# A change to a kernel

A Trainium2 kernel in Tile. Each change is traced through the code before it is run; then its result is given, and at the end why.

## The inputs

From the reference program:

~~~python
D_MODEL = 1024
BATCH = 1
SEQ = 512
DEPTH = 1
HEAD_DIM = 64
FOX_HEADS = 8
FOX_WIDTH = FOX_HEADS * HEAD_DIM
DIFF_HEADS = 4
DIFF_QK_WIDTH = DIFF_HEADS * 2 * HEAD_DIM
DIFF_V_DIM = 2 * HEAD_DIM
DIFF_V_WIDTH = DIFF_HEADS * DIFF_V_DIM
IN_WIDTH = 3 * FOX_WIDTH + FOX_HEADS + 2 * DIFF_QK_WIDTH + DIFF_V_WIDTH + 2 * D_MODEL
MEM_LEN = 256
CROSS_HEADS = 4
CROSS_WIDTH = CROSS_HEADS * HEAD_DIM
N_GROUPS = 4
EXPERTS_PER_GROUP = 8
N_EXPERTS = N_GROUPS * EXPERTS_PER_GROUP
TOP_K = 2
D_FF_EXPERT = 512
MOE_BLOCK = 256
Q_BLOCK = 128
ROPE_THETA = 10000.0
NORM_EPS = 1e-6
SUBLN_EPS = 1e-5
FGATE_BIAS_INIT = 3.0
kernel_name = 'hybrid_fox_diffattn_hmoe_block'
~~~

The reference program's inputs, by name, type and shape:

~~~text
x: float32 [1, 512, 1024]
mem: float32 [1, 256, 1024]
positions: int32 [1, 512]
g_mix: float32 [1, 1024]
w_in: float32 [1, 1024, 5128]
b_fgate: float32 [1, 8]
w_branch_a: float32 [1, 512, 1024]
w_branch_b: float32 [1, 512, 1024]
w_out: float32 [1, 1024, 1024]
lambda_q1: float32 [1, 64]
lambda_k1: float32 [1, 64]
lambda_q2: float32 [1, 64]
lambda_k2: float32 [1, 64]
g_diff_sub: float32 [1, 128]
g_cross: float32 [1, 1024]
g_mem: float32 [1, 1024]
w_cq: float32 [1, 1024, 256]
w_ckv: float32 [1, 1024, 512]
w_co: float32 [1, 256, 1024]
g_ffn: float32 [1, 1024]
w_group: float32 [1, 1024, 4]
b_group: float32 [1, 4]
w_expert: float32 [1, 1024, 32]
b_expert: float32 [1, 32]
w_exp_gate: float32 [1, 32, 1024, 512]
w_exp_up: float32 [1, 32, 1024, 512]
w_exp_down: float32 [1, 32, 512, 1024]
g_final: float32 [1024]
~~~

## The kernel

This version passes the check below. Parts that the changes do not touch are left out, as marked.

~~~python
import math
from contextlib import ExitStack
from fractions import Fraction
import concourse.bass as bass
import concourse.tile as tile
from concourse import mybir
from concourse.bass import ds
from concourse._compat import with_exitstack
F32 = mybir.dt.float32
F32R = mybir.dt.float32r
BF = mybir.dt.bfloat16
I32 = mybir.dt.int32
AF = mybir.ActivationFunctionType
OP = mybir.AluOpType
AX = mybir.AxisListType
P = 128
D = 1024
S = 512
NT = S // P
KD = D // P
MEM = 256
NE = 32
CAP = 64
QUAD = 4
NEG = -1.0e30
# ... lines 26 to 35 stand in the diff
def tile_hybrid_block(
    ctx: ExitStack,
    tc: tile.TileContext,
    x, mem, positions, g_mix, w_in, b_fgate, w_branch_a, w_branch_b, w_out,
    lambda_q1, lambda_k1, lambda_q2, lambda_k2, g_diff_sub, g_cross, g_mem,
    w_cq, w_ckv, w_co, g_ffn, w_group, b_group, w_expert, b_expert,
    w_exp_gate, w_exp_up, w_exp_down, g_final, inv_freq, out,
):
    nc = tc.nc
    V, A, PE, G = nc.vector, nc.scalar, nc.tensor, nc.gpsimd
    cp = ctx.enter_context(tc.tile_pool(name="cp", bufs=1))
    pgp = ctx.enter_context(tc.tile_pool(name="pgp", bufs=NPG))
    ps = ctx.enter_context(tc.tile_pool(name="ps", bufs=1, space=bass.MemoryType.PSUM))
    ctx.enter_context(tc.manual_schedule())
    wstack, cstack = ExitStack(), ExitStack()
    c2 = cstack.enter_context(tc.tile_pool(name="c2", bufs=1, side="right"))
    c1 = wstack.enter_context(tc.tile_pool(name="c1", bufs=1))
    wk = wstack.enter_context(tc.tile_pool(name="wk", bufs=2))
    def page(shape, dt, name):
        return pgp.tile(list(shape), dt, name=name, tag="pg")
    bufs = {"w": 7, "pt": 5, "xn": 3, "tiny": 32, "ld": NLD}
    def work(shape, dt, name, tag="w"):
        return wk.tile(list(shape), dt, name=name, tag=tag, bufs=bufs[tag])
    def half(shape, dt, name):
        return work(shape, dt, name, "pt")
    def big(name, shape=(P, D), dt=F32, tag="xn"):
        return work(shape, dt, name, tag)
    def tiny(shape, name, dt=F32):
        return work(shape, dt, name, "tiny")
    def bank(name, tag):
        return ps.tile([P, 512], F32, name=name, tag=tag, bufs={"a": 2, "s": 4, "y": 2}[tag])
# ... lines 67 to 70 left out
    X = [page([P, 2, D], F32, f"x{i}") for i in range(2)]
    def xt(t):
        return X[t // 2][:, t % 2]
    def gvec(src, name, tag="xn"):
        t = big(name, tag=tag)
        nc.sync.dma_start(t, bcast(src, D))
        return t
    A.preload_act_table_set("natural_log_exp_and_others")
    for j in range(2):
        nc.sync.dma_start(xt(0)[:, 512 * j:512 * j + 512], xv[:, 0, 512 * j:512 * j + 512])
    gb = gvec(g_mix, "gb_mix")
    class Stream:
        def __init__(self):
            self.spec, self.raw, self.hl = [], {}, {}
# ... lines 85 to 87 left out
            self.scale, self.new, self.land, self.ahead = {}, {}, {}, {}
        def add(self, src, k, n):
            self.spec.append((src, k, n))
            return len(self.spec) - 1
        def load(self, upto):
            while self.loaded < min(upto, 2 * len(self.spec), self.done + self.ahead.get(self.loaded // 2, NLD)):
# ... lines 94 to 104 left out
                if i in self.scale:
                    G.tensor_tensor(raw, raw, self.scale[i][:, sl, None].to_broadcast([P, k // 2, n]), op=OP.mult)
                self.loaded += 1
        def split(self, upto):
            while self.done < min(upto, 2 * len(self.spec)):
                i, j = divmod(self.done, 2)
                self.load(self.done + 1)
                _, k, n = self.spec[i]
                if j == 0:
                    self.hl[i] = [self.new.get((i, u), page)([P, k, n], F32R, f"w{u}{i}") for u in "hl"]
                hi, lo = self.hl[i]
                sl = slice(j * k // 2, (j + 1) * k // 2)
                split(hi[:, sl], lo[:, sl], self.raw[self.done], G if self.done in self.pool else V)
                self.done += 1
                self.load(self.done + 4)
        def use(self, i, j=0):
            self.split(2 * i + 1 + j)
            self.next = 2 * i + 3 + j
            if not self.lazy:
                self.more()
            return self.hl[i]
        def more(self):
            self.split(self.next)
    def split(hi, lo, src, E=V):
        A.activation(hi, src, AF.Copy)
        E.tensor_tensor(lo, src, hi.bitcast(F32), op=OP.subtract)
    W = Stream()
    def wcols(col):
        return W.add(wv[:, :, col:col + 256], KD, 256)
# ... lines 134 to 148 left out
    nc.sync.dma_start(xt(1), xv[:, 1])
    W.load(2)
    for t in range(2, NT):
        nc.sync.dma_start(xt(t), xv[:, t])
    jp = c1.tile([P, P], F32, name="jp")
    G.iota(jp, pattern=[[1, P]], base=0, channel_multiplier=-1, allow_small_or_imprecise_dtypes=True)
    identf = cp.tile([P, P], F32, name="identf")
    V.tensor_scalar(identf, jp, 0.0, None, op0=OP.is_equal)
    epsd = cp.tile([P, 1], F32, name="epsd")
# ... lines 158 to 162 left out
    lg_r = c1.tile([P, KD, 8], F32, name="lg_r")
    def small(src, shape, apl, name, dt=F32):
        t = c1.tile(shape, dt, name=name)
# ... lines 166 to 175 left out
    gcc = c1.tile([P, KD], F32, name="gcc")
    nc.gpsimd.dma_start(gcc, g_cross[0].rearrange("(k p) -> p k", p=P))
    gfc = cp.tile([P, KD], F32, name="gfc")
    nc.gpsimd.dma_start(gfc, g_ffn[0].rearrange("(k p) -> p k", p=P))
    gfn = cp.tile([P, KD], F32, name="gfn")
    nc.gpsimd.dma_start(gfn, g_final.rearrange("(k p) -> p k", p=P))
    wr = c2.tile([P, KD, 36], F32, name="wr")
# ... lines 183 to 189 left out
        G.tensor_scalar(v, ss, inv_n, eps, op0=OP.mult, op1=OP.add)
# ... lines 191 to 204 left out
        V.scalar_tensor_tensor(t, yf, v, yf, op0=OP.mult, op1=OP.mult)
        V.tensor_scalar(t, t, -0.5, 1.5, op0=OP.mult, op1=OP.add)
        y2 = tiny([P, 1], f"{name}_z")
        V.tensor_tensor(y2, yf, t, op=OP.mult)
        return y2
    def rms_stat(src, name, pool=False, halves=False):
        junk = work([P, D], BF, name + "_j")
# ... lines 212 to 221 left out
        A.activation(ln, ss, AF.Ln, scale=1.0 / D, bias=epsd)
        r0 = tiny([P, 1], name + "_r0")
        A.activation(r0, ln, AF.Exp, scale=-0.5)
        v = tiny([P, 1], name + "_v")
        if not pool:
            V.tensor_scalar(v, ss, 1.0 / D, 1e-6, op0=OP.mult, op1=OP.add)
            return newton(r0, v, name)
        G.tensor_scalar(v, ss, 1.0 / D, 1e-6, op0=OP.mult, op1=OP.add)
        t, y = tiny([P, 1], name + "_t"), tiny([P, 1], name + "_z")
        G.tensor_tensor(t, r0, v, op=OP.mult)
        G.tensor_tensor(t, t, r0, op=OP.mult)
        G.tensor_scalar(t, t, -0.5, 1.5, op0=OP.mult, op1=OP.add)
        G.tensor_tensor(y, r0, t, op=OP.mult)
        return y
    def rms(src, g, name, n=1, r=None):
        r = r or rms_stat(src, name, halves=n > 1)
        xn = big(name + "_n")
        for j in range(n):
            sl = slice(D // n * j, D // n * (j + 1))
# ... lines 241 to 245 left out
    def mm3(o, lh, ll, rh, rl, first, last):
        PE.matmul(o, lh, rh, start=first, stop=False)
        PE.matmul(o, lh, rl, start=False, stop=False)
        PE.matmul(o, ll, rh, start=False, stop=last)
    def gemm(o, nk, lh, ll, rh, rl, mid=None):
        for k in range(nk):
            if mid is not None and 2 * k == nk:
                mid()
            mm3(o, lh(k), ll(k), rh(k), rl(k), k == 0, k == nk - 1)
    HH = [page([P, 4, S], F32R, f"hh{q}") for q in range(2)]
    HL = [page([P, 4, S], F32R, f"hl{q}") for q in range(2)]
    def hk(H, k, sl=slice(0, S)):
        return H[k // 4][:, k % 4, sl]
    fv = page([P, NT, 512], F32, "fv")
    def nat_unit(chunk, t, dst, d0, name, nt=1, mid=None):
        wh, wl = W.use(chunk, t // 2)
        o = bank(f"{name}p{t}", "a")
        for i in range(nt):
            sl = slice((t + i) * P, (t + i + 1) * P)
            gemm(o[:, 256 * i:256 * i + 256], KD, lambda k: hk(HH, k, sl), lambda k: hk(HL, k, sl),
                 lambda k: wh[:, k, :], lambda k: wl[:, k, :], mid)
        return lambda: A.activation(dst[:, t:t + nt, d0:d0 + 256],
                                    o[:, 0:256 * nt].rearrange("p (t d) -> p t d", d=256), AF.Copy)
    def t_unit(chunk, j, evac, name):
        wh, wl = W.use(chunk, j)
        o = bank(f"{name}p{j}", "a")
        sl = slice(j * P, (j + 1) * P)
        gemm(o, KD, lambda k: wh[:, k, sl], lambda k: wl[:, k, sl], lambda k: hk(HH, k), lambda k: hk(HL, k))
        return lambda: evac(j, o)
    xn = [rms(xt(0), gb, "nx0", 2)]
    def h_trans(t):
        pts = []
        for q in range(2):
            pt = bank(f"tx{t}{q}", "s")
            t4(pt, xn[t][:, q * 512:(q + 1) * 512])
            pts.append(pt.rearrange("p (a b) -> p a b", b=P))
        return pts
    def h_split(t, pts):
        sl = slice(t * P, (t + 1) * P)
        for q in range(2):
            split(HH[q][:, :, sl], HL[q][:, :, sl], pts[q])
    def h_next(t):
        pts = h_trans(t)
        r = rms_stat(xt(t + 1), f"nx{t + 1}") if t + 1 < NT else None
        h_split(t, pts)
        if r is not None:
            xn.append(rms(xt(t + 1), gb, f"nx{t + 1}", r=r))
# ... lines 293 to 296 left out
    W.split(1)
    h_split(0, pts)
    xn.append(rms(xt(1), gb, "nx1"))
# ... lines 300 to 343 left out
    A.activation(lna, ea, AF.Ln, bias=1.0)
    logf = work([P, NT, 8], F32, "logf")
    V.scalar_tensor_tensor(logf, zf, 0.0, lna, op0=OP.min, op1=OP.subtract)
    trif = c1.tile([P, P], F32, name="trif")
    V.tensor_scalar(trif, jp, 0.0, None, op0=OP.is_ge)
    identb = c1.tile([P, P], BF, name="identb")
    V.tensor_scalar(identb, jp, 0.0, None, op0=OP.is_equal)
    maskb = c1.tile([P, P], BF, name="maskb")
    V.tensor_scalar(maskb, jp, 0.0, NEG, op0=OP.is_gt, op1=OP.mult)
    ltb = c2.tile([P, P], BF, name="ltb")
    V.tensor_scalar(ltb, jp, 0.0, None, op0=OP.is_ge)
    cT = big("cT", (64, S), F32R)
    jm = c1.tile([64, 8], F32, name="jm")
    G.iota(jm, pattern=[[-1, 8]], base=0, channel_multiplier=1, allow_small_or_imprecise_dtypes=True)
# ... lines 358 to 361 left out
    V.tensor_tensor(sel8, jm, jm2, op=OP.add)
# ... lines 363 to 387 left out
        G.tensor_scalar(gcc, gcc, 0.125, None, op0=OP.mult)
# ... lines 389 to 404 left out
        G.tensor_tensor(k, k, kh, op=OP.subtract)
# ... lines 406 to 413 left out
    def rotary_tables():
        hf = scratch(5)
        G.tensor_scalar(hf, rot["ang"], 0.5, None, op0=OP.mult)
        z2 = scratch(6)
        G.tensor_tensor(z2, hf, hf, op=OP.mult)
# ... lines 419 to 425 left out
        G.tensor_tensor(sp, sp, hf, op=OP.mult)
        cn = horner([(-1.0) ** i / math.factorial(2 * i) for i in range(8)], scratch(10))
        sn = scratch(7)
        G.tensor_tensor(sn, sp, cn, op=OP.mult)
        G.tensor_scalar(sn, sn, 2.0, None, op0=OP.mult)
        cs = scratch(8)
        G.tensor_tensor(cs, sp, sp, op=OP.mult)
# ... lines 433 to 456 left out
        V.scalar_tensor_tensor(lam, es[0], LAM0, es[1], op0=OP.add, op1=OP.subtract)
# ... lines 458 to 464 left out
    class Fox:
# ... lines 466 to 499 left out
        def combine(self):
            ri = tiny([P, 2], f"ri{self.pr}{self.b}")
            V.reciprocal(ri, self.ls)
            for i in range(2):
                p = self.p[i][:, 0:self.n]
                V.tensor_scalar(p, p, ri[:, i:i + 1], None, op0=OP.mult)
# ... lines 506 to 529 left out
    late = []
# ... lines 531 to 556 left out
    class Diff:
# ... lines 558 to 582 left out
        def combine(self):
            g, b, n = self.g, self.b, self.n
            ri = tiny([P, 4], f"dr{g}{b}")
            V.reciprocal(ri, self.ls)
            rl = tiny([P, 4], f"dm{g}{b}")
            V.tensor_scalar(rl, ri, lam, None, op0=OP.mult)
            for u in range(2):
                p1, p2 = self.p[2 * u], self.p[2 * u + 1]
                V.tensor_scalar(p2[:, 0:n], p2[:, 0:n], rl[:, 2 * u + 1:2 * u + 2], None, op0=OP.mult)
                V.scalar_tensor_tensor(p1[:, 0:n], p1[:, 0:n], ri[:, 2 * u:2 * u + 1], p2[:, 0:n],
                                       op0=OP.mult, op1=OP.subtract)
# ... lines 594 to 622 left out
        def scale(self):
# ... lines 624 to 659 left out
        sl = slice(t * P, (t + 1) * P)
# ... lines 661 to 673 left out
        sl = slice(j * P, (j + 1) * P)
# ... lines 675 to 685 left out
    for c in range(4):
        c_ga.append(wcols(3080 + 256 * c))
        if c % 2 == 1:
            c_wa.append(W.add(wbr[0][:, :, 256 * (c - 1):256 * (c + 1)], 4, 512))
    for c in range(4):
        c_gb.append(wcols(4104 + 256 * c))
        if c == 3:
            for i in range(2):
                c_kv[i] = W.add(ckv[:, :, 256 * i:256 * i + 256], KD, 256)
        if c % 2 == 1:
            c_wb.append(W.add(wbr[1][:, :, 256 * (c - 1):256 * (c + 1)], 4, 512))
    GT = {}
    def gate_unit(br_, c, j):
        key = (br_, c // 2)
        if key not in GT:
            GT[key] = page([P, 4, S], F32, f"g{br_}{c // 2}")
        d = GT[key][:, 2 * (c % 2) + j]
        return t_unit((c_ga, c_gb)[br_][c], j, lambda j, o: A.activation(d, o, AF.Tanh, scale=0.5), f"w{br_}{c}")
    MH, ML = {}, {}
    def branch_unit(br_, c, j):
# ... lines 706 to 708 left out
        sl = slice(j * P, (j + 1) * P)
        gemm(o, 4, lambda k: wh[:, k, sl], lambda k: wl[:, k, sl], lambda k: YH[:, k, :], lambda k: YL[:, k, :])
        def evac():
# ... lines 712 to 715 left out
            if not MH:
                for i in range(2):
                    MH[i] = page([P, KD, S // 2], F32R, f"mh{i}")
                    ML[i] = page([P, KD, S // 2], F32R, f"ml{i}")
            V.tensor_tensor(ga, ga, GT[0, c][:, j], op=OP.add)
            for i in range(2):
                sl = slice(i * S // 2, (i + 1) * S // 2)
                A.activation(MH[i][:, 4 * c + j], ga[:, sl], AF.Copy, scale=0.5)
                V.scalar_tensor_tensor(ML[i][:, 4 * c + j], ga[:, sl], 0.5, MH[i][:, 4 * c + j].bitcast(F32),
                                       op0=OP.mult, op1=OP.subtract)
# ... lines 726 to 728 left out
    def u_fv1():
        for t in range(0, NT, 2):
            units.append(lambda t=t: nat_unit(c_fv[1], t, fv, 256, "fv1", 2))
    def u_dv(c):
        for t in range(0, NT, 2):
            units.append(lambda t=t: nat_unit(c_dv[c], t, dv, 256 * c, f"dv{c}", 2))
    u_fv1()
    for w in range(2):
        for j in range(2):
            units.append(lambda w=w, j=j: fox_unit(1, w, j))
    for w in range(2):
        for j in range(2):
            units.append(lambda w=w, j=j: rope_unit(0, w, j))
    u_dv(0)
    for w in range(2):
        for j in range(2):
            units.append(lambda w=w, j=j: rope_unit(1, w, j))
    u_dv(1)
    for br_ in range(2):
        for c in range(4):
            for j in range(2):
                if (br_, c) == (1, 3):
                    units.append(lambda j=j: mem_trans(j))
                units.append(lambda br_=br_, c=c, j=j: gate_unit(br_, c, j))
            if (br_, c) == (0, 3):
                units.append(lambda: mem_load())
            if (br_, c) == (1, 0):
                units.append(lambda: mem_stat())
            if (br_, c) in ((1, 1), (1, 2)):
                units.append(lambda c=c: mem_norm(c - 1))
            if (br_, c) == (1, 3):
                for i in range(2):
                    for j in range(2):
                        units.append(lambda i=i, j=j: kv_unit(i, j))
            if c % 2 == 1:
                for j in range(4):
                    units.append(lambda br_=br_, c=c, j=j: branch_unit(br_, c // 2, j))
    wov = w_out[0].rearrange("(k p) n -> p k n", p=P)
    c_wo = [W.add(wov[:, :, 256 * c:256 * c + 256], KD, 256) for c in range(4)]
    c_cq = W.add(w_cq[0].rearrange("(k p) n -> p k n", p=P), KD, 256)
    W.scale[c_cq] = gcc
    c_co = W.add(w_co[0].rearrange("(k p) n -> p k n", p=P), 2, D)
# ... lines 771 to 774 left out
    def unit():
        ev = None
        while ev is None:
            ev = units.pop()()
        return ev
    prev = fin = done = rows = None
    W.lazy = True
    Fox(0, 0).prep()
    for n, it in enumerate(its):
        it.scores()
        it.soft()
        while late:
            late.pop(0)()
        fe = rows() if rows is not None else None
        ev = unit()
        if fe is not None:
            fe()
        fin2 = prev.av() if prev is not None else None
# ... lines 793 to 804 left out
        it.combine()
        if fin is not None and isinstance(done, Diff):
            done.scale()
        W.more()
        if isinstance(it, Diff):
            ev()
            while late:
                late.pop(0)()
            ev = unit()
            W.more()
# ... lines 815 to 824 left out
        if n == 15:
            YB["h"] = page([P, 4, S], F32R, "ybh")
            YB["l"] = page([P, 4, S], F32R, "ybl")
        done, prev, fin = prev, it, fin2
# ... lines 829 to 832 left out
    fin2 = prev.av()
# ... lines 834 to 837 left out
    prev.scale()
# ... lines 839 to 841 left out
    while units:
        unit()()
        if len(units) == 4:
            X = [page([P, 2, D], F32, f"xr{i}") for i in range(2)]
            for i in range(2):
                nc.sync.dma_start(X[i], xv[:, 2 * i:2 * i + 2])
        if len(units) < 4:
            W.split(2 * c_wo[1] + 2 - len(units))
    A.preload_act_table_set("natural_log_exp_and_others")
    wstack.close()
    pg2 = ctx.enter_context(tc.tile_pool(name="pg2", reuse_waits="tile", bufs=NPG2))
    gq = ctx.enter_context(tc.tile_pool(name="gq", reuse_waits="tile", bufs=1))
    wk = wstack.enter_context(tc.tile_pool(name="wk2", reuse_waits="tile", bufs=2))
    bufs = {"w": 1, "tiny": 32, "q": 2, "qt": 1, "y": 1, "hT": 2, "R": NT}
    def page2(shape, dt, name):
        return pg2.tile(list(shape), dt, name=name, tag="pg2")
    W.new[c_co, "h"] = page2
    def out_unit(t, c, *more):
        wh, wl = W.hl[c_wo[c]]
        o = {}
        for u in (t, *more):
            o[u] = bank(f"wop{c}{u}", "a")[:, 0:256]
            for k in range(KD - 1 if more else KD):
                out_part(o[u], u, wh, wl, k)
        for u in (t, *more):
            if more:
                out_part(o[u], u, wh, wl, KD - 1)
            xs = xt(u)[:, 256 * c:256 * c + 256]
            V.tensor_tensor(xs, o[u], xs, op=OP.add)
    def out_part(o, t, wh, wl, k):
        sl = slice(t % 2 * P, (t % 2 + 1) * P)
        mm3(o, MH[t // 2][:, k, sl], ML[t // 2][:, k, sl], wh[:, k, :], wl[:, k, :], k == 0, k == KD - 1)
    CX = {}
    def x_stat(t, name, pool=False):
        CX[name, t] = rms_stat(xt(t), f"{name}{t}", pool)
    def cross_trans(t):
        CX["h", t] = c = page2([P, 2, KD, P], F32R, f"chl{t}")
        pts = [bank(f"tc{t}{q}", "s") for q in range(2)]
        for q in range(2):
            t4(pts[q], xt(t)[:, q * 512:(q + 1) * 512])
        for q in range(2):
            split(c[:, 0, 4 * q:4 * q + 4], c[:, 1, 4 * q:4 * q + 4], pts[q].rearrange("p (a b) -> p a b", b=P))
    def cross_q(t):
        c = CX["h", t]
        wh, wl = W.hl[c_cq]
        o = bank(f"cq{t}", "a")[:, 0:256]
        gemm(o, KD, lambda k: c[:, 0, k], lambda k: c[:, 1, k], lambda k: wh[:, k, :], lambda k: wl[:, k, :])
        CX["q", t] = q = work([P, 256], F32, f"cqn{t}", "q")
        A.activation(q, o, AF.Copy, scale=CX["nc", t])
    def cross_qt(t):
# ... lines 892 to 894 left out
        split(q[:, 0], q[:, 1], pt[:, 0:256].rearrange("p (a b) -> p a b", b=P))
    def cross_scores(t):
        CX["s", t] = banks = [bank(f"cs{t}{i}", "s") for i in range(2)]
        q, k = CX["qt", t], M["k"]
        for m in range(2):
            for u, w in ((0, 0), (0, 1), (1, 0)):
                for i in range(2):
                    r = slice(64 * i, 64 * i + 64)
                    PE.matmul(banks[i][:, m * MEM:(m + 1) * MEM], q[r, u, m], k[r, 2 * w + m], start=(m + u + w == 0),
                              stop=(u == 1), skip_group_check=True)
    def cross_soft(t):
        mx = tiny([P, 4], f"cmx{t}")
        CX["l", t] = ls = tiny([P, 4], f"cls{t}")
        CX["pp", t] = pp = page2([P, 2, 2, S], F32, f"cp{t}")
        CX["p", t] = p = [pp[:, 0, i].rearrange("p (m k) -> p m k", m=2) for i in range(2)]
        for i in range(2):
            b = CX["s", t][i]
            V.tensor_reduce(mx[:, 2 * i:2 * i + 2], b.rearrange("p (m k) -> p m k", m=2), axis=AX.X, op=OP.max,
# ... lines 913 to 923 left out
    def cross_ptrans(t):
        CX["pt", t] = r = []
        for i in range(2):
# ... lines 927 to 930 left out
            r.append(w)
    def cross_av(t):
# ... lines 933 to 941 left out
        split(y[:, 0], y[:, 1], yo[:, 0:256].rearrange("p (a b) -> p a b", b=P))
    def cross_out(t):
        wh, wl = W.hl[c_co]
        y = CX["yT", t]
        for c in range(2):
            o = bank(f"co{t}{c}", "a")
            sl = slice(512 * c, 512 * c + 512)
            gemm(o, 2, lambda k: y[:, 0, k], lambda k: y[:, 1, k], lambda k: wh[:, k, sl], lambda k: wl[:, k, sl])
# ... lines 950 to 967 stand in the diff
            pt = bank(f"tr{t}{q}", "s")
            t4(pt, xt(t)[:, q * 512:(q + 1) * 512])
            (V.tensor_copy if q == 0 else A.copy)(hT[:, 4 * q:4 * q + 4].rearrange("p a b -> p (a b)"), pt)
    def router(t):
        hT = CX["hT", t]
        o = bank(f"lg{t}", "y")
        for k in range(KD):
            PE.matmul(o[0:36, 0:P], wr[:, k], hT[:, k], start=(k == 0), stop=(k == KD - 1))
# ... lines 976 to 978 left out
    def router_t(t):
        o = bank(f"lgt{t}", "y")
        PE.transpose(o[:, 0:36], CX["lT", t], identf[0:36, 0:36])
        V.scalar_tensor_tensor(L[:, t], o[:, 0:36], CX["nf", t], br, op0=OP.mult, op1=OP.add)
    def iota(shape, pattern, base, mult, name, pool=cp):
        t = pool.tile(shape, F32, name=name)
        G.iota(t, pattern=pattern, base=base, channel_multiplier=mult, allow_small_or_imprecise_dtypes=True)
        return t
    down4 = iota([P, 4], [[-1, 4]], 8, 0, "down4", c2)
    down32 = iota([P, NE], [[-1, NE]], 64, 0, "down32", c2)
    slot_f = iota([P, CAP], [[1, CAP]], 1, 0, "slot_f")
# ... lines 990 to 992 left out
    G.tensor_tensor(slot_p, slot_p, ge64, op=OP.add)
    identr = cp.tile([NE, NE], BF, name="identr")
    G.tensor_copy(identr, identf[0:NE, 0:NE])
    Mb = c2.tile([P, NT, NE], BF, name="Mb")
    Wh = [cp.tile([P, NT, NE], F32, name=f"Wh{i}") for i in range(2)]
    mm_ = cp.tile([P, NT, 3], F32, name="mm_")
    def route(t):
        R = work([P, 4, NE + 4], F32, f"R{t}", "R")
        el, ec, pn, e2 = (R[:, i, 0:NE] for i in range(4))
        g1, gp = R[:, 0, NE:NE + 4], R[:, 1, NE:NE + 4]
        gi, k0, k1 = (R[:, 2, NE + i:NE + i + 1] for i in range(3))
# ... lines 1004 to 1010 left out
        def top(k, v):
            return lambda: V.tensor_reduce(k, v, axis=AX.X, op=OP.max)
        def compare(out, v, k, op, by=None):
            return lambda: V.tensor_scalar(out, v, k, by, op0=op, **({} if by is None else {"op1": OP.mult}))
        return [
            top(mg, L[:, t, 0:4]),
            ranked(g1, L[:, t, 0:4], mg, down4),
            top(gi, g1),
            compare(gp, g1, gi, OP.not_equal, -3.0e38),
            masked(el, L[:, t, 4:36], gp[:, :, None].to_broadcast([P, 4, 8]), m0),
# ... lines 1021 to 1035 left out
    rk = cp.tile([P, NT, NE], F32, name="rk")
    GQ, XG = {}, {}
    def ranks(t):
        if t == 0:
            CX["pr"] = bank("pr", "y")
        for u in range(t + 1):
            PE.matmul(CX["pr"][:, t * NE:(t + 1) * NE], ltb if u == t else onesb, Mb[:, u], start=(t == 0),
                      stop=(u == t), skip_group_check=True)
        V.tensor_tensor(rk[:, t], CX["pr"][:, t * NE:(t + 1) * NE], Mb[:, t], op=OP.mult)
    def onehot(q, t):
        if t == 0:
# ... lines 1047 to 1056 stand in the diff
                      start=(first and u == "h"), stop=(t == NT - 1 and u == "l"), skip_group_check=True)
    def gather0(t, i):
        if t == 0 and i == 0:
            CX["g0"] = [bank(f"ga{i}", "s") for i in range(4)]
# ... lines 1061 to 1073 stand in the diff
                for u, w in enumerate((w_exp_gate, w_exp_up)):
                    src = w[0, e] if isinstance(e, int) else w[0][ds(e, 1)].rearrange("o k f -> (o k) f")
                    nc.sync.dma_start(t[:, u], src.rearrange("(k p) f -> p k f", p=P)[:, 2 * i:2 * i + 2])
            else:
                t = new([P, 2, D], F32, f"dn{i}")
                src = w_exp_down[0, e] if isinstance(e, int) else w_exp_down[0][ds(e, 1)].rearrange("o k f -> (o k) f")
                nc.sync.dma_start(t, src.rearrange("(k p) f -> p k f", p=P)[:, 2 * (i - 4):2 * (i - 4) + 2])
            return t
        def load(self, new):
            while self.next in EARLY:
                self.next += 1
            if self.next < 6 * NE:
                self.pool[self.next] = new
                self.one(self.next, new)
                self.next += 1
        def one(self, n, new):
            p, r = divmod(n, 12)
            a, i = (r // 4, r % 4) if r < 8 else (r % 2, 4 + (r - 8) // 2)
            if n < 6 * NE - 4:
                self.pages[2 * p + a, i] = self.fetch(new, 2 * p + a, i)
                return
            self.pages[2 * p + a, i] = new([P, 2, D], F32, f"dn{i}")
            if n < 6 * NE - 1:
                return
            es = (2 * p, 2 * p + 1)
            for j in range(2):
                sl = slice(512 * j, 512 * j + 512)
                for i in (4, 5):
                    for k in (slice(0, 1), slice(1, 2)) if (j, i) == (1, 5) else (slice(0, 2),):
                        for e in es:
                            src = w_exp_down[0, e].rearrange("(k p) f -> p k f", p=P)
# ... lines 1105 to 1111 stand in the diff
        W.use(c_wo[c], 1)
        if c == 0:
            out_unit(0, c, 1)
        else:
            out_unit(0, c)
            out_unit(1, c)
    W.split(2 * c_cq + 2)
    for step in """T0 N0 U20 Q0 U21 K0 T1 N1 U30 U22 W Q1 S0 M0 K1 U23 U31 N2 T2 S1 P0 Q2 M1 U32 A0 U33 K2 T3 O0 N3 S2
# ... lines 1120 to 1127 stand in the diff
        elif f == "E":
            EX.load(page)
        elif f == "W":
            W.split(2 * c_co + 2)
        elif f == "z":
            route_step(t)
        elif f == "g":
            gather0(t, int(step[3]))
        elif f == "M":
# ... lines 1137 to 1143 stand in the diff
        EX.load(page2 if 10 <= n < 10 + NPG2 else page)
    pr = CX["pr"]
    for u in range(NT):
        PE.matmul(pr[:, NT * NE:NT * NE + NE], onesb, Mb[:, u], start=False, stop=(u == NT - 1),
                  skip_group_check=True)
    whl = cp.tile([P, NT, NE, 2], F32R, name="whl")
    cnti = cp.tile([1, NE + 1], I32, name="cnti")
    wstack.close()
    cstack.close()
    mk = ctx.enter_context(tc.tile_pool(name="mk", reuse_waits="tile", bufs=2))
# ... lines 1154 to 1160 stand in the diff
        A.activation(ge, ge, AF.Exp)
        gw = mt([P, NT], "gw", bufs=1)
        V.tensor_reduce(gw, ge, axis=AX.X, op=OP.add)
        ex = mt([P, NT], "ex", bufs=1)
        V.tensor_tensor(ex, mm_[:, :, 1], mm_[:, :, 0], op=OP.subtract)
        A.activation(ex, ex, AF.Exp)
        V.scalar_tensor_tensor(gw, ex, 1.0, gw, op0=OP.add, op1=OP.mult)
        V.reciprocal(gw, gw)
        V.tensor_tensor(ex, gw, ex, op=OP.mult)
        for o, w in zip(Wh, (gw, ex)):
            V.tensor_tensor(o, o, w[:, :, None].to_broadcast([P, NT, NE]), op=OP.mult)
        V.tensor_tensor(Wh[0], Wh[0], Wh[1], op=OP.add)
        split(whl[:, :, :, 0], whl[:, :, :, 1], Wh[0])
        cnt = mt([1, NE + 1], "cnt", F32, 1)
        V.tensor_copy(cnt[:, 0:NE], pr[0:1, NT * NE:NT * NE + NE])
        V.tensor_reduce(cnt[:, NE:NE + 1], pr[0:1, NT * NE:NT * NE + NE], axis=AX.X, op=OP.max)
        V.tensor_copy(cnti, cnt)
    WS = {}
    mA = mt([P, 5, 256], "A", F32, 1)
# ... lines 1180 to 1198 stand in the diff
        gather_out(q, kb, o)
    def slot_weights(q):
        o = bank("ws", "s")
        for i in range(2):
            for t in range(NT):
                PE.matmul(o[:, 4 * i:4 * i + 4], GQ[q][:, t, 2 * i:2 * i + 2].rearrange("p e s -> p (e s)"),
                          whl[:, t, QUAD * q + 2 * i:QUAD * q + 2 * i + 2].rearrange("p e u -> p (e u)"),
                          start=(i + t == 0), stop=(t == NT - 1), skip_group_check=True)
        w = mt([P, 2], "ws")
        for a in range(2):
            r = slice(CAP * a, CAP * a + CAP)
            V.tensor_reduce(w[r], o[r, 0:8].rearrange("p (i a u) -> p i a u", a=2, u=2)[:, :, a], axis=AX.X, op=OP.add)
        WS[2 * q], WS[2 * q + 1] = w[:, 0:1], w[:, 1:2]
    def gate_up(gu, xg, w, i):
        for j in range(2):
            for f in range(2):
                PE.matmul(gu[64 * f:64 * f + 64, :], xg(2 * i + j), w[:, :, j, 256 * f:256 * f + 256],
                          start=(i + j == 0), stop=(i + j == 4))
    def silu_mul(gu, th, h):
        A.activation(th, gu[:, 0:256], AF.Tanh, scale=0.5)
        V.scalar_tensor_tensor(th, th, 1.0, gu[:, 0:256], op0=OP.add, op1=OP.mult)
        V.tensor_tensor(h, th, gu[:, 256:512], op=OP.mult)
        return h
    def hidden_t(h, hT):
        pt = bank("pth", "s")
        t4(pt, h, 2)
        A.activation(hT.rearrange("p a b s -> p (a b s)"), pt[:, 0:256], AF.Copy, scale=0.5)
        return hT
    def slot4(t):
        return t.rearrange("p (a b s) -> p a b s", a=2, b=2)
    def down(hT, w, f, y, js=(0, 1)):
        for j in js:
            for a in range(len(hT)):
                PE.matmul(y[j][64 * a:64 * a + 64, :], hT[a][:, f % 2, f // 2], w(a, f)[:, f % 2, 512 * j:512 * j + 512],
                          start=(f == 0), stop=(f == 3))
    def down_out(y, ws, rows, y2=None, js=(0, 1)):
        y2 = y2 or mt([P, 2, 2, FF], "Y", F32R, 1)
        yh, yl = y2[:, 0], y2[:, 1]
        for j in js:
# ... lines 1238 to 1262 stand in the diff
        for a in range(2):
            PE.matmul(o[64 * a:64 * a + 64, :], identr[:, 2 * p + a:2 * p + a + 1].to_broadcast([NE, CAP]), rkT,
                      start=True, stop=True)
        oh = mt([P, S], "ohT", F32R, 1)
        V.tensor_scalar(oh, o, slot_p, None, op0=OP.is_equal)
        return oh
    def ranks_t():
        prt = bank("prt", "y")
        for t in range(NT):
# ... lines 1272 to 1278 stand in the diff
                ce = nc.values_load(cnti[0:1, ds(e, 1)], min_val=0, max_val=S)
                with tc.If(ce > CAP):
                    pages = [EX.fetch(page2 if i < spare else page, e, i) for i in range(6)]
# ... lines 1282 to 1288 stand in the diff
                    V.tensor_copy(wte, whl[:, :, ds(e, 1)].rearrange("p t o u -> p t (o u)"))
                    for c in range(1, S // CAP):
                        with tc.If(ce > c * CAP):
                            V.tensor_scalar(rke, rke, -float(CAP), None, op0=OP.add)
                            g = so[:, 0:256].rearrange("p (t s) -> p t s", t=NT)
# ... lines 1294 to 1313 stand in the diff
                            V.tensor_reduce(wse, ow[0:CAP, 0:2], axis=AX.X, op=OP.add)
                            po = bank("poh", "s")
                            for t in range(NT):
                                PE.transpose(po[0:CAP, t * P:(t + 1) * P], g[:, t].bitcast(F32), identf)
                            V.tensor_copy(oh, po[0:CAP, :])
                            gu = bank("guo", "y")
                            for i in range(4):
                                gate_up(gu, lambda k: xg[:, k], pages[i], i)
                            hT = [hidden_t(silu_mul(gu, sa[:, 768:1024], sa[:, 768:1024]), slot4(sa[:, 256:512]))]
                            y = [bank(f"ydo{j}", "y") for j in range(2)]
                            for f in range(4):
                                down(hT, lambda a, f: pages[4 + f // 2], f, y)
# ... lines 1326 to 1332 stand in the diff
        PE.matmul(b, identf, at(t)[:, 512:], start=True, stop=False)
# ... lines 1334 to 1340 stand in the diff
            gather0(NT - 1, i + 1)
        for i in [0, 1] if i == 0 else [i + 1] if i < 3 else []:
            for j in range(2):
                gather_out(0, 2 * i + j, CX["g0"][i][:, 256 * j:256 * j + 256])
    gfin = []
    def gain_rows():
        dg = page([P, KD, P], F32, "dg")
        ones = mA[:, 4, 0:P]
        G.memset(ones, 1.0)
        V.tensor_tensor(dg, identf[:, None, :].to_broadcast([P, KD, P]), gfn[:, :, None].to_broadcast([P, KD, P]),
                        op=OP.mult)
        gfin.append(gq.tile([P, D], F32, name="gfin", tag="G"))
        for j in range(2):
            o = bank(f"gf{j}", "s")
            PE.matmul(o, ones, dg[:, 4 * j:4 * j + 4].rearrange("p a b -> p (a b)"), start=True, stop=True)
            A.activation(gfin[0][:, 512 * j:512 * j + 512], o, AF.Copy)
    prev = None
# ... lines 1358 to 1363 stand in the diff
            sl = slice((2 * qi + a) * CAP, (2 * qi + a + 1) * CAP)
            gu = bank(f"gu{e}", "a")
            for i in range(4):
                if e == 0:
# ... lines 1368 to 1412 stand in the diff
    st = mt([P, NT, 8], "st", bufs=1)
    y2 = mt([P, 2, 2, FF], "Y", F32R, 1)
    def down_half(j, fs=range(4)):
        for f in fs:
            down(hT, lambda a, f: EX.pages[2 * p + a, 4 + f // 2], f, y, (j,))
    def rows(o, t, j, first):
        for u in range(2):
            PE.matmul(o, oh[:, t * P:(t + 1) * P], y2[:, u, j], start=first and u == 0, stop=(u == 1))
    def half_sum(t):
        b = bank(f"cl{t}", "sass"[t])
        rows(b, t, 0, True)
        xs = at(t)[:, 0:512]
        V.tensor_tensor(xs, b, xs, op=OP.add)
    def half_stat(t):
        xs = at(t)[:, 0:512]
        if t < NT // 2:
            A.activation(junk, xs, AF.Square, accum_out=st[:, t, 0:1])
        else:
            V.tensor_tensor_reduce(junk2, xs, xs, 1.0, 0.0, OP.mult, OP.add, st[:, t, 0:1])
        G.tensor_scalar(st[:, t, 2:3], st[:, t, 0:1], 1.0 / D, 1e-6, op0=OP.mult, op1=OP.add)
    def half_gain(t):
        xs = at(t)[:, 0:512]
        G.tensor_tensor(xs, xs, gfin[0][:, 0:512], op=OP.mult)
    def last(t):
        if t == NT - 1:
            x_bank(t)
        rows(xb[t], t, 1, False)
        s1, q, ln, r0 = (st[:, t, i:i + 1] for i in range(1, 5))
        A.activation(junk, xb[t], AF.Square, accum_out=s1)
        A.activation(ln, s1, AF.Ln, scale=1.0 / D, bias=q)
        A.activation(r0, ln, AF.Exp, scale=-0.5)
    def factor(t):
        s1, q, _, r0, v, w, r = (st[:, t, i:i + 1] for i in range(1, 8))
        E = V if t in (0, NT - 1) else G
        E.tensor_scalar(v, s1, 1.0 / D, q, op0=OP.mult, op1=OP.add)
# ... lines 1448 to 1451 left out
    def norm(t):
        r = st[:, t, 7:8]
        xo = page([P, D], F32, "xo")
        if t == 0:
            V.tensor_scalar(xo[:, 0:512], at(t)[:, 0:512], r, None, op0=OP.mult)
        else:
            A.activation(xo[:, 0:512], at(t)[:, 0:512], AF.Copy, scale=r)
        V.scalar_tensor_tensor(xo[:, 512:], xb[t], r, gfin[0][:, 512:], op0=OP.mult, op1=OP.mult)
        for sl in (slice(0, 512), slice(512, D)) if t in (0, NT - 1) else (slice(0, D),):
# ... lines 1461 to 1500 left out
def kernel(**inputs):
# ... lines 1502 to 1509 left out
    for name in _INS + ['inv_freq']:
        a = _np.ascontiguousarray(given[name])
        arrays[f"in_{name}_dram"] = a
        args.append(nc.dram_tensor(f"in_{name}_dram", a.shape, _mybir.dt.from_np(a.dtype), kind="ExternalInput").ap())
    for i, (shape, dtype) in enumerate(_OUTS):
        dt = _mybir.dt.from_np(_np.dtype(dtype))
        args.append(nc.dram_tensor(f"out_{i}_dram", shape, dt, kind="ExternalOutput").ap())
# ... lines 1517 to 1521 left out
~~~

## The check

Each version is built for the chip and then run in the instruction-level simulator with its race detector on. The run must end, and the outputs must be finite and agree with the reference within bounds. A version can fail by a data race, a semaphore race, a deadlock, NaN or inf, wrong values, a read of memory that it has not written, or a refusal by the build. The simulator fills memory that was never written with NaN and refuses most reads of bytes that still belong to an earlier tile. Tile gives a tile its slot at its first write; tiles of one tag take their slots in the order in which the code first writes them, while other ready work may be reordered; a deadlock over slots is found when the kernel is built. The race detector takes semaphore waits and drains, with what follows from them, as order. Queue order serves between TensorE's matmuls and transposes, except in the row-tile case below; on another engine it does not order a compute instruction's write after an earlier compute instruction's read, whatever the distance. It also counts as data races, when nothing orders them, two engines on one PSUM bank and 32-partition quadrant, reads included; two matmuls from different row tiles of one tiling mode into one bank and quadrant; and two Pool instructions in which different Q7 cores both read or both write the same 16 partitions, the cores being counted from each operand's start partition. A wait on an engine's compute instruction covers its earlier compute instructions. Most reads of SBUF or PSUM bytes last written under another tensor's name are refused, padding included.

## Change 1, to the kernel above

~~~diff
--- before.py
+++ after.py
@@ -26,10 +26,8 @@
 NPG = 18
 NLD = 3
 NPG2 = 4
-RING = 17
+RING = 15
 EARLY = {10: "Z", 11: "Y"}
-KEPT = (12,)
-GK = 1
 FF = 512
 LAM0 = 0.8 - 0.6 * math.exp(-0.0)
 @with_exitstack
@@ -950,18 +948,16 @@
             xs = xt(t)[:, sl]
             V.tensor_tensor(xs, o, xs, op=OP.add)
     L = cp.tile([P, NT, 36], F32, name="L")
-    rhl = cp.tile([P, NT, 2], F32R, name="rhl")
     def ffn_split(t):
         if t % 2 == 0:
             for u in "hl":
                 CX[u, t // 2] = page([P, 2, D], F32R, f"hn{u}{t // 2}")
         h, l = CX["h", t // 2][:, t % 2], CX["l", t // 2][:, t % 2]
-        A.activation(h, xt(t), AF.Copy)
-        G.tensor_tensor(l, xt(t), h.bitcast(F32), op=OP.subtract)
+        r = CX["nf", t]
+        A.activation(h, xt(t), AF.Copy, scale=r)
+        V.scalar_tensor_tensor(l, xt(t), r, h.bitcast(F32), op0=OP.mult, op1=OP.subtract)
     def ffn_stat(t):
         x_stat(t, "nf", True)
-        G.tensor_copy(rhl[:, t, 0:1], CX["nf", t])
-        G.tensor_tensor(rhl[:, t, 1:2], CX["nf", t], rhl[:, t, 0:1].bitcast(F32), op=OP.subtract)
     def x_trans(t):
         CX["hT", t] = hT = work([P, KD, P], F32, f"hT{t}", "hT")
         for q in range(2):
@@ -1047,10 +1043,6 @@
             GQ[q] = gq.tile([P, NT, QUAD, CAP], F32R, name="G", tag="G")
         V.tensor_tensor(GQ[q][:, t], rk[:, t, QUAD * q:QUAD * q + QUAD, None].to_broadcast([P, QUAD, CAP]),
                         slot_f[:, None, :].to_broadcast([P, QUAD, CAP]), op=OP.is_equal)
-    def slot_norm(q, t, o):
-        for u in range(2):
-            PE.matmul(o, rhl[:, t, u:u + 1].to_broadcast([P, P]), GQ[q][:, t].rearrange("p e s -> p (e s)"),
-                      start=(t + u == 0), stop=(t + u == NT))
     def gather(q, kb, t, o, first):
         for u in "hl":
             PE.matmul(o, CX[u, t // 2][:, t % 2, kb * P:(kb + 1) * P], GQ[q][:, t].rearrange("p e s -> p (e s)"),
@@ -1061,13 +1053,10 @@
         o = CX["g0"][i].rearrange("p (j s) -> p j s", j=2)
         for j in range(2):
             gather(0, 2 * i + j, t, o[:, j], t + j == 0)
-    def norm0(t):
-        if t == 0:
-            CX["rs0"] = bank("rs0", "a")
-        slot_norm(0, t, CX["rs0"][:, 0:QUAD * CAP])
     class Experts:
         def __init__(self):
             self.pages, self.pool, self.next = {}, {}, 0
+            self.early = {}
         def fetch(self, new, e, i):
             if i < 4:
                 t = new([P, 2, 2, FF], F32, f"gu{i}")
@@ -1105,7 +1094,7 @@
                             nc.sync.dma_start(self.pages[e, i][:, k, sl], src[:, 2 * (i - 4):2 * (i - 4) + 2][:, k, sl])
         def used(self, *ns):
             for n in ns:
-                if n not in EARLY and n not in KEPT:
+                if n != max(EARLY):
                     self.load(self.pool[n])
     EX = Experts()
     for c in range(4):
@@ -1120,8 +1109,8 @@
         M2 Q3 P1 X0 K3 F0 A1 S3 M3 P2 R0 O1 L0 P3 F1 z0.0 A2 X1 z0.1 A3 O2 z0.2 z0.3 R1 O3 L1 z0.4 z0.5 z1.0
         E E E E H0 z0.6 H1 z1.1 z1.2 F3 X2 z0.7 z0.8 z1.3 z1.4 z0.9 z0.10 z1.5 z0.11 z1.6 z1.7 z0.12 z0.13 F2 z1.8
         R2 X3 L2 r0 z1.9 o0 H2 z2.0 z1.10 z1.11 z2.1 z1.12 z2.2 z2.3 z2.4 z1.13 R3 g0.0 z2.5 z2.6 r1 L3 z2.7
-        z2.8 g0.1 z3.0 z2.9 o1 z2.10 n0 z3.1 g0.3 z2.11 H3 z3.2 z2.12 z2.13 g0.2 g1.3 z3.3 r2 z3.4 g1.0 g1.1
-        z3.5 z3.6 n1 o2 z3.7 z3.8 z3.9 g1.2 z3.10 z3.11 g2.0 z3.12 z3.13 g2.1 g2.3 r3 g2.2 o3 n2""".split():
+        z2.8 g0.1 z3.0 z2.9 o1 z2.10 z3.1 g0.3 z2.11 H3 z3.2 z2.12 z2.13 g0.2 g1.3 z3.3 r2 z3.4 g1.0 g1.1
+        z3.5 z3.6 o2 z3.7 z3.8 z3.9 g1.2 z3.10 z3.11 g2.0 z3.12 z3.13 g2.1 g2.3 r3 g2.2 o3""".split():
         f, t = step[0], int(step[1]) if len(step) > 1 else 0
         if f == "U":
             out_unit(t, int(step[2]))
@@ -1137,7 +1126,7 @@
             cross_soft(t)
             cross_scale(t)
         else:
-            {"N": lambda t: x_stat(t, "nc"), "F": ffn_stat, "r": ranks, "n": norm0, "o": lambda t: onehot(0, t), "X": x_trans, "T": cross_trans, "Q": cross_q, "K": cross_qt, "S": cross_scores, "P": cross_ptrans,
+            {"N": lambda t: x_stat(t, "nc"), "F": ffn_stat, "r": ranks, "o": lambda t: onehot(0, t), "X": x_trans, "T": cross_trans, "Q": cross_q, "K": cross_qt, "S": cross_scores, "P": cross_ptrans,
              "A": cross_av, "O": cross_out, "H": ffn_split, "R": router,
              "L": router_t}[f](t)
     for n in range(len(EX.pool), RING):
@@ -1154,7 +1143,8 @@
     def mt(shape, name, dt=F32, bufs=2):
         return mk.tile(list(shape), dt, name=name, tag=name, bufs=bufs)
     for n, tag in EARLY.items():
-        EX.one(n, lambda shape, dt, name: mk.tile(list(shape), dt, name=name, tag=tag, bufs=1))
+        EX.pool[n] = lambda shape, dt, name, tag=tag: mt(shape, tag, dt, 1)
+        EX.one(n, EX.pool[n])
     def weights():
         ge = mt([P, NT, 4], "ge", bufs=1)
         V.tensor_tensor(ge, L[:, :, 0:4], mm_[:, :, 2:3].to_broadcast([P, NT, 4]), op=OP.subtract)
@@ -1180,19 +1170,8 @@
     def gather_out(q, kb, o):
         if kb == 0:
             XG[q] = XG[q - 1] if q else page([P, KD, QUAD * CAP], F32, "xg")
-        V.scalar_tensor_tensor(XG[q][:, kb], o, gfc[:, kb:kb + 1], XG["r"], op0=OP.mult, op1=OP.mult)
-    def slots_norm(q):
-        XG["r"] = r = mA[:, 4]
-        if q == 0:
-            o = CX["rs0"]
-        else:
-            o = bank("rs", "s")
-            for t in range(NT):
-                slot_norm(q, t, o[:, 0:QUAD * CAP])
-        A.activation(r, o[:, 0:QUAD * CAP], AF.Copy)
+        A.activation(XG[q][:, kb], o, AF.Copy, scale=gfc[:, kb:kb + 1])
     def gather_all(q, kb):
-        if kb == 0:
-            slots_norm(q)
         o = bank(f"ga{kb}", "s")[:, 0:QUAD * CAP]
         for t in range(NT):
             gather(q, kb, t, o, t == 0)
@@ -1238,25 +1217,16 @@
             A.activation(yh[rows, j], y[j][rows], AF.Copy, scale=ws)
             V.scalar_tensor_tensor(yl[rows, j], y[j][rows], ws, yh[rows, j].bitcast(F32), op0=OP.mult, op1=OP.subtract)
         return yh[rows], yl[rows]
-    acc = []
-    def at(t):
-        return acc[t // 2][:, t % 2]
-    def combine(y, oh, t, first=False):
+    at = xt
+    def combine(y, oh, t):
         banks = [bank(f"cb{j}", "s") for j in range(2)]
-        if first and t % 2 == 0:
-            acc.append(mt([P, 2, D], "Z", F32, 1) if t == 0 else page2([P, 2, D], F32, "acc1"))
         for u in range(2):
             for j in range(2):
                 PE.matmul(banks[j], oh[:, t * P:(t + 1) * P], y[u][:, j], start=(u == 0), stop=(u == 1))
         for j in range(2):
             sl = slice(512 * j, 512 * j + 512)
             xs = at(t)[:, sl]
-            if first:
-                h, l = (CX[u, t // 2][:, t % 2, sl].bitcast(F32) for u in "hl")
-                V.tensor_tensor(xs, banks[j], h, op=OP.add)
-                G.tensor_tensor(xs, xs, l, op=OP.add)
-            else:
-                V.tensor_tensor(xs, banks[j], xs, op=OP.add)
+            V.tensor_tensor(xs, banks[j], xs, op=OP.add)
     rkT = mA[0:NE, 3].bitcast(BF)
     def slots_t(p):
         o = bank("oh", "s")
@@ -1272,7 +1242,7 @@
             PE.transpose(prt[0:NE, t * P:(t + 1) * P], rk[:, t], identf)
         A.activation(rkT, prt[0:NE, :], AF.Copy)
     def overflow():
-        spare = NPG2 - 1 - sum(EX.pool[n] is page2 for n in range(6 * NE - 8, 6 * NE))
+        spare = NPG2 - sum(EX.pool[n] is page2 for n in range(6 * NE - 8, 6 * NE))
         mreg = nc.values_load(cnti[0:1, NE:NE + 1], min_val=0, max_val=S)
         with tc.If(mreg > CAP):
             with tc.For_i(0, NE, 1) as e:
@@ -1282,7 +1252,7 @@
                     sa = page([P, 1024], F32, "sa")
                     so = page([P, 1024], F32R, "oho")
                     oh = so[0:CAP, 256:768]
-                    sb = mA[:, 4, 0:16 + CAP]
+                    sb = mA[:, 2, 0:16]
                     rke, wse = sb[:, 0:NT], sb[0:CAP, 4:5]
                     V.tensor_copy(rke, rk[:, :, ds(e, 1)].rearrange("p t o -> p (t o)"))
                     wte = so[:, 768:776].rearrange("p (t u) -> p t u", u=2)
@@ -1294,20 +1264,13 @@
                             V.tensor_tensor(g, rke[:, :, None].to_broadcast([P, NT, CAP]),
                                             slot_f[:, None, :].to_broadcast([P, NT, CAP]), op=OP.is_equal)
                             xg = sa[:, 256:768].rearrange("p (k s) -> p k s", k=KD)
-                            o = bank("rso", "s")[:, 0:CAP]
-                            for t in range(NT):
-                                for u in range(2):
-                                    PE.matmul(o, rhl[:, t, u:u + 1].to_broadcast([P, P]), g[:, t], start=(t + u == 0),
-                                              stop=(t + u == NT))
-                            rsb = sb[:, 16:16 + CAP]
-                            V.tensor_copy(rsb, o)
                             for kb in range(KD):
                                 o = bank("gao", "s")[:, 0:CAP]
                                 for t in range(NT):
                                     for u in "hl":
                                         PE.matmul(o, CX[u, t // 2][:, t % 2, kb * P:(kb + 1) * P], g[:, t],
                                                   start=(t == 0 and u == "h"), stop=(t == NT - 1 and u == "l"))
-                                V.scalar_tensor_tensor(xg[:, kb], o, gfc[:, kb:kb + 1], rsb, op0=OP.mult, op1=OP.mult)
+                                V.tensor_scalar(xg[:, kb], o, gfc[:, kb:kb + 1], None, op0=OP.mult)
                             ow = bank("wso", "s")
                             for t in range(NT):
                                 PE.matmul(ow[0:CAP, 0:2], g[:, t], wte[:, t], start=(t == 0), stop=(t == NT - 1))
@@ -1326,7 +1289,6 @@
                             y = down_out(y, wse, slice(0, CAP))
                             for t in range(NT):
                                 combine(y, oh, t)
-    norm0(NT - 1)
     xb = {}
     def x_bank(t):
         xb[t] = b = bank(f"xb{t}", "assy"[t])
@@ -1334,7 +1296,6 @@
     def first_rows(i):
         if i == 0:
             gather0(NT - 1, 0)
-            slots_norm(0)
         if i == 1:
             ranks_t()
         if i < 3:
@@ -1358,6 +1319,7 @@
     for p in range(NE // 2):
         q, qi = divmod(p, 2)
         more = q + 1 < NE // QUAD
+        final = not more and qi == 1
         h = []
         for a in range(2):
             e = 2 * p + a
@@ -1368,45 +1330,46 @@
                     first_rows(i)
                 gate_up(gu, lambda k: XG[q][:, k, sl], EX.pages[e, i], i)
                 EX.used(12 * p + 4 * a + i)
-                if a == 0 and prev is not None:
-                    combine(prev[0], prev[1], i, p == 1)
-                if e == 1 and i == 1:
-                    slot_weights(0)
-                    for t in range(NT):
-                        onehot(1, t)
-                if a == 1 and i == 1:
-                    hT = [hidden_t(h[0], slot4(mA[:, 1]))]
                 if e == NE - 1 and i == 0:
                     overflow()
                 if e == NE - 3 and i == 1:
                     gain_rows()
-                if e == NE - 1 and i > 0:
-                    x_bank(i - 1)
             if e == 0:
                 weights()
-            h.append(silu_mul(gu, mA[:, 0], mA[:, 0]))
-            if a == 0:
-                oh = slots_t(p)
-            if more and qi == 0 and a == 0 and p > 0:
+            h.append(silu_mul(gu, mA[:, 4 * a], mA[:, 4 * a]))
+            if a == 0 and more and qi == 0 and p > 0:
                 for t in range(NT):
                     onehot(q + 1, t)
-        late = range(GK, KD) if more and qi == 1 else ()
+            if a == 0 and final:
+                for t in range(NT):
+                    combine(*prev, t)
+        hT = [hidden_t(h[0], slot4(mA[:, 1]))]
+        if p == 0:
+            slot_weights(0)
+            for t in range(NT):
+                onehot(1, t)
+        late = more and qi == 1
+        for t in range(NT):
+            if late:
+                for kb in (2 * t, 2 * t + 1):
+                    gather_all(q + 1, kb)
+            if final and t < 3:
+                x_bank(t)
+            elif prev is not None and not final:
+                combine(*prev, t)
+            if t == 1:
+                hT.append(hidden_t(h[1], slot4(mA[:, 2])))
         if late:
-            for kb in range(GK):
-                gather_all(q + 1, kb)
-        hT.append(hidden_t(h[1], slot4(mA[:, 2])))
+            slot_weights(q + 1)
+        oh = slots_t(p)
         y = [bank(f"yd{j}", "y") for j in range(2)]
-        if not more and qi == 1:
+        if final:
             break
         for f in range(4):
             down(hT, lambda a, f: EX.pages[2 * p + a, 4 + f // 2], f, y)
             if f % 2 == 1:
                 EX.used(12 * p + 8 + f // 2 * 2, 12 * p + 9 + f // 2 * 2)
         prev = (down_out(y, WS[p], slice(0, P)), oh)
-        for kb in late:
-            gather_all(q + 1, kb)
-        if late:
-            slot_weights(q + 1)
     A.preload_act_table_set("natural_log_exp_and_others")
     ov = out[0].rearrange("(t p) d -> p t d", p=P)
     junk, junk2 = (page([P, 512], BF, f"junk{i}") for i in range(2))
~~~

### Trace

1. The diff by hunk:
 - Constants: RING 17 to 15; KEPT and GK go.
 - `rhl` goes. `ffn_split` scales by `CX["nf", t]` and writes `l` on Vector.
 - `slot_norm`, `norm0`, bank `rs0` (tag a) and steps n0 to n2 go.
 - `used` skips only n = 11. EARLY tiles get pools through `mt`, tags Z and Y.
 - `gather_out` becomes an ACT copy with scale `gfc`; `slots_norm` goes.
 - `at = xt`; `acc` and the `first` branch go.
 - `overflow`: spare without the -1, `sb` in `mA[:, 2, 0:16]`, no norm bank.
 - Expert loop: combines, `slots_t`, `onehot`, gathers, `hidden_t` and `x_bank` move; h goes to `mA[:, 0]` and `mA[:, 4]`.

2. Is the arithmetic still right? Now h + l = x·r. Gathering copies a row through a one-hot, and `scale=gfc[:, kb:kb + 1]` adds the gain. The router still scales its raw logits by `CX["nf", t]`. The residual is x itself in X, where it was h + l. Each token gets the same value as before.

3. Does `CX["nf", 3]` live until H3? F3 allocates it, L3 and H3 read it. Between F3 and H3 only F2 takes a set of tinies, about six of 32 slots. `wstack.close()` comes after H3. The new operands are SBUF fp32 with [P,1] scalars, legal on ACT and Vector.

4. Single buffers. `ohT` has one slot: for p = 1 to 14 `combine(*prev, t)` precedes `slots_t(p)`; for p = 15 the combines stand after a = 0, also before `slots_t`. Tile Y: the p = 14 rows are read by those combines before `overflow()` at e = 31 writes Y. For p = 0, `pages[1, 5]` in Y is read by down at f = 2, 3 before `down_out`. Each prev is combined once. Order holds in all three.

5. `mA` rows: h0 in 0, hT0 in 1, hT1 in 2, rkT in 3, h1 and `ones` in 4. `gain_rows` at e = 29 reads `ones` before `silu_mul` for e = 29 writes row 4. Overflow's `mA[:, 2]` comes before hT1 of p = 15. All bytes carry the name of one tile, and tracked dependencies order them.

6. PSUM: for p = 15, xb0 (tag a) follows the two gu banks; gu30 has been read by its `silu_mul`, so a slot frees. xb1, pth, xb2 and oh fit in the four s banks. For p = 0, yd0 and yd1 take y after `prt` and `pr`. Nothing there waits for a later reader.

7. Page slots at the start. `page` has NPG = 18. Held: X 2 (now until the end, since `at = xt`), hn 4 (`overflow` reads `CX[u, t // 2]`), XG 1. Ring loads: four E steps give n = 0 to 3; `range(4, 15)` gives eleven more, 4 to 9 and 12 to 16. Of these, loop values 10 to 13 use `page2`, which gives 12 to 15; loop value 14 gives 16 on `page`. So pages hold 0 to 9 and 16, eleven tiles. 11 + 2 + 4 + 1 = 18: full, and XG[0] just fits.

8. The ring in steady state. next = 17. used(0) to used(9) load 17 to 26 on page; used(10) loads 27 on Z; used(11) is skipped; used(12) to used(15) load 28 to 31 on page2; used(16) loads 32 on page. From 28 on, pool[n] = pool[n-16]. Residues mod 16: 0 to 10 page, 11 Z, 12 to 15 page2. Pages go from tile to tile with none spare.

9. `overflow` at e = 31, i = 0, after used(184). 188 to 191 are residues 12 to 15, page2, so spare = 4 - 4 = 0, and 187 is on Z. Of the page residues 185 and 186 are alive. 11 - 2 = 9 pages are free, and `sa`, `so` and six fetches need 8. That fits.

10. `gain_rows` takes one more: `dg = page([P, KD, P], F32, "dg")`, at `e == NE - 3 and i == 1`, e = 29, p = 14. Is a page free there? The call just before is used(12·14 + 4 + 1) = used(173). Loads 176 to 186 were issued at used(160) to used(170), residues 0 to 10, all eleven on page. 172 and 173, just used, are residues 12 and 13, page2, so their release gives `page` nothing. 187 is on Z; 188 and 189 are page2 and not yet written.

11. The other seven: X0 and X1 are still accumulators, read by combine, `x_bank` and `half_sum`; the four hn pages have a reader in `overflow` at e = 31; XG[7] is read by `gate_up` for e = 29 to 31. So 11 + 2 + 4 + 1 = 18 are held and `dg` is the nineteenth.

12. Which release comes first? 176 and 177 are the p = 14 down weights `pages[28, 4]` and `pages[29, 4]`, read by `down(...)` at f = 0, 1, after the whole a loop. The Vector write of `dg` must wait for a page. But `PE.matmul(o, ones, dg[...])` stands before those down matmuls on the TensorE queue and needs `dg`. The kernel runs under `tc.manual_schedule()`, and the Trainium skill's TensorE page says MATMULs start and complete in program order. The Vector queue also holds `silu_mul` of e = 29 behind `dg`, which hT and down need. That closes a cycle: dg write, release of a page, down of p = 14, gf matmul, dg write.

13. Does this count agree with the kernel before the change? There the loads were 0 to 9 and 13 to 18, with 12 kept: period 16 again, page residues 0 to 12, thirteen pages, X released. 13 + 4 + 1 = 18. At used(173) tile 172 (residue 12, page) was done, and its successor 188 is only written by the block at n = 191. So twelve ring pages were held and one was free for `dg`. The new mapping turns residue 12 into page2 and 11 into Z, which removes that free page.

14. Weighing: values, single buffers, banks and overflow space close. The page shortage at e = 29 does not depend on data or timing, and the slot allocation at build meets it before any run. Forecast: a deadlock over the `pg` slots, through `dg`.

Verdict before the run: it deadlocks (chance of passing: 10 in 100).

### Result

The version deadlocked.

~~~text
DeadlockException: Deadlock detected!
Tile dg_7960 (needed by I-7962, InstTensorTensor from kernel.py::1311) is waiting for a slot of tag 'pg' of pool 'pgp' (bufs=18); all of that tag's slots are held by dn4_7722, dn4_7728, dn5_7734, dn5_7740, gu0_7892, gu0_7922, gu1_7895, gu1_7929, gu2_7906, gu2_7936, gu3_7909, hnh0_4984, hnh1_5082, hnl0_4985, hnl1_5083, xg_5259, xr0_3776, xr1_3777.
Tile dn5_7974 (needed by I-7982, InstDMACopy from kernel.py::1094) is waiting for a slot of tag 'pg2' of pool 'pg2' (bufs=4); all of that tag's slots are held by dn4_7954, dn4_7959, gu2_7704, gu3_7711.
If the tiles on a line above must be live at the same time, raise bufs= for their tag or give some of them another tag.
  line 1480, in kernel: with _tile.TileContext(nc) as tc:
~~~

## Trying a fix

Steps 10 to 12 found it: `dg_7960` wants a nineteenth slot of `pg` (bufs=18); `dn5_7974`, waiting in `pg2`, is stuck behind it. Slots of 172 and 173, freed by e = 29, are in `pg2`, so `dg` belongs on `page2`.

~~~diff
--- before.py
+++ after.py
@@ -1306,5 +1306,5 @@
     gfin = []
     def gain_rows():
-        dg = page([P, KD, P], F32, "dg")
+        dg = page2([P, KD, P], F32, "dg")
         ones = mA[:, 4, 0:P]
         G.memset(ones, 1.0)
~~~

At `gain_rows` tiles 172 and 173 have had their last read, and 188 to 191 are first written at n = 191, later, so `dg` gets a slot at once. The five tiles then share four slots: `dg` is released by its two matmuls, which wait for no later load, so the last of them is served. `overflow` still finds nine free pages for eight tiles. The part of p = 15 behind the deadlock, and the simulated run, remain untested. Chance of passing: 82 in 100.

The patched version passed the check.

The run confirms that the build finds slots for `dg`, that the values agree and that no race is found in the simulator; the patched version was not run on a chip. The patch cures the fault: `dg` takes a slot whose readers stand earlier. Every part of the change stays. The price is that five tiles now share the four `pg2` slots, so one of the last down loads may wait for the readers of `dg`. Whether the inputs enter `overflow` is not shown.

## Why change 1 failed

Tiles of one tag get their slots in the order of their first writes, and a full tag waits for a release. Under `tc.manual_schedule()`, and when no other slot of the tag comes free, a release that stands behind the waiting tile's own reader on TensorE never comes. The check text gives the order of the slots, the builder's message shows the wait and the holders, and the queue order of step 12 gives the rest. Before the change, tile 172 was a ring page already read, and X was not the accumulator, so one page was free for `dg`.

On a chip. The build stops while the instructions are being ordered, so no program exists and nothing reaches a chip.

The trace in hindsight. Steps 10 to 12 decided it, and the message confirms them: the holders are the same 11 + 4 + 1 + 2. Step 13's contrast with the earlier kernel also recounts: page residues 0 to 12, with one page free. The first result left steps 2 to 6 and 9 untested, since the build stopped. The patched version's pass speaks for steps 2 to 6, and its build for the slot count of step 9; whether the inputs enter `overflow` at run time is not shown, so what steps 4 and 5 say of it may not have run. Step 3 rested partly on left-out lines of `rms_stat`. Step 10 also held the cure: the two tiles whose release gives `page` nothing leave room on `page2`, where `dg` is first written before 188 to 191.

To carry over. When a change keeps tiles alive longer or remaps a ring between pools, recount the holders of each tag at every allocation, the one-off ones included. Where the tag is full, check that some release comes that does not wait, through an engine queue or through data, for that tile's own first write or for anything that needs it.
